# A change to a kernel

A Trainium2 kernel in raw Bass. Each change is traced through the code before it is run; then its result is given, and at the end why.

## The inputs

From the reference program:

~~~python
D_MODEL = 1024
BATCH = 1
SEQ = 256
DEPTH = 1
HEAD_DIM = 64
D_MIX = D_MODEL
MOBA_HEADS = (D_MIX // 2) // HEAD_DIM
NSA_HEADS = (D_MIX // 2) // HEAD_DIM
NSA_KV_GROUPS = 2
MOBA_BLOCK = 256
MOBA_TOPK = 3
MOBA_QCHUNK = 32
NSA_CMP_LEN = 32
NSA_CMP_STRIDE = 16
NSA_CMP_HIDDEN = 256
NSA_SLC_BLOCK = 64
NSA_SLC_TOPN = 16
NSA_WINDOW = 512
NSA_QCHUNK = 64
NSA_N_GATES = 3
REL_BUCKETS = 32
REL_MAX_EXACT = REL_BUCKETS // 2
REL_MAX_DIST = 128
N_BIAS_HEADS = MOBA_HEADS + NSA_HEADS
D_FF = 2816
RMS_EPS = 1e-6
PROJ_SIZES = (MOBA_HEADS * HEAD_DIM,) * 3 + (NSA_HEADS * HEAD_DIM,) + (NSA_KV_GROUPS * HEAD_DIM,) * 6 + (NSA_HEADS * NSA_N_GATES,)
D_IN_PROJ = sum(PROJ_SIZES)
PROJ_SPLITS = tuple(int(s) for s in np.cumsum(PROJ_SIZES)[:-1])
MIX_WIDTH = D_MODEL
PLE_DIM = 256
DA_WIDTH = MIX_WIDTH // 2
DA_HEADS = 4
DA_V_DIM = DA_WIDTH // DA_HEADS
DA_HEAD_DIM = DA_V_DIM // 2
ROT_DIM = DA_HEAD_DIM // 4
ROPE_THETA = 500000.0
Q_BLOCK = 128
HG_HEADS = 4
CHUNK = 64
def setup_inputs(seed=0):
    out = dict(first_inputs(seed))
    for name, value in second_inputs(seed + 1).items():
        if name != "x":
            out[name + "_2"] = value
    return out
def setup_inputs(seed=0):
    import zlib
    import numpy as np
    out = dict(_drawn_inputs(seed))
    spreads = {}
    factors = {'cmp_pos_k': 3.38,
     'lam_q1_2': 6.765,
     'lam_k1_2': 5.739,
     'lam_q2_2': 174.272,
     'hg_lb_gamma_2': 3.766,
     'hg_norm_g_2': 2.847,
     'ffn_conv_b_2': 6.377,
     'norm_ple_g_2': 21.254,
     'lam_k2_2': 64.0,
     'da_subln_g_2': 3.359,
     'norm_ffn_g_2': 2.862}
    for name, (base, spread) in spreads.items():
        noise = np.random.default_rng([zlib.crc32(name.encode()), seed]).standard_normal(out[name].shape)
        drawn = base * np.exp(spread * noise) if base else spread * noise
        out[name] = jnp.asarray(drawn.astype(out[name].dtype))
    for name, factor in factors.items():
        out[name] = (out[name] * factor).astype(out[name].dtype)
    return out
~~~

## The kernel

This version passes the check below. Parts that the changes do not touch are left out, as marked.

~~~python
import math
from contextlib import ExitStack
import numpy as np
import concourse.bass as bass
from concourse import mybir
F32 = mybir.dt.float32
F32R = mybir.dt.float32r
BF16 = mybir.dt.bfloat16
I32 = mybir.dt.int32
ALU = mybir.AluOpType
ACT = mybir.ActivationFunctionType
AX = mybir.AxisListType
P = 128
S = 256
M = S // P
D = 1024
KT = D // P
DFF = 2816
HID = 256
STEPS = DFF // HID
HD = 64
UNIT = 1024
RING = 6
# ... lines 24 to 33 left out
U_KW = U_FFN1 + 6 * STEPS
U_KC = U_KW + 4
U_QB = U_KC + 4
# ... lines 37 to 40 left out
U_VA = U_KA + 4
U_OUT1 = U_VA + 4
U_FFN2 = U_OUT1 + 8
U_IN2 = U_FFN2 + 6 * STEPS
U_OUT2 = U_IN2 + 32
# ... lines 46 to 59 left out
REV = 384
# ... lines 61 to 81 left out
def program(nc, t, out):
    ctx = ExitStack()
    with ctx:
# ... lines 85 to 87 left out
        def sem(name):
            if name not in sems:
                sems[name] = ctx.enter_context(nc.semaphore(name))
            return sems[name]
# ... lines 92 to 98 left out
        hhi = sb("h_hi", 2 * S, F32R)
        hlo = sb("h_lo", 2 * S, F32R)
        sg = sb("sg", 2 * HID)
        hb = sb("hb", M * 2 * HID)
# ... lines 103 to 111 left out
        bank = [ctx.enter_context(nc.psum_tensor(f"bank{i}", [P, 512], F32)) for i in range(8)]
        def av(off, shape, p0=0, np_=P, tensor=arena, row=ARENA):
            n = 1
            for s_ in shape:
                n *= s_
            dims, step = [], n
            for s_ in shape:
                step //= s_
                dims.append([step, s_])
            return bass.AP(tensor=tensor[:].tensor, offset=p0 * row + off, ap=[[row, np_]] + dims)
# ... lines 122 to 151 left out
        VBD = a1.take(512)
        CS = a1.take(240)
        CE = a1.take(240)
        CET = a1.take(256)
# ... lines 156 to 181 left out
        SS, MS, RSTD = 0, 2, 4
        NM, DEN, RC, CF = 8, 160, 208, 256
        GATES = 32
        RST8, LB, OML, LBT, LAM, LAMT = 304, 308, 316, 324, 340, 344
        COS, SIN, TRIG = 352, 368, 384
        DNM, DDEN, DRC, CW = 0, 448, 464, 496
        QSS, QMS, QR = 80, 96, 112
        CMX, CDEN, CRC, CCF = 80, 96, 112, 128
        def sm(off, n=1, p0=0, np_=P):
            return small[p0:p0 + np_, off:off + n]
# ... lines 192 to 199 left out
        def fills_at(s_):
            return s_ < 10 and s_ % 2 == 0
# ... lines 202 to 216 left out
        BLOCK1_COLS = {U_KW: 2560, U_KC: 2048, U_QB: 1536, U_QA: 0, U_KA: 512, U_VA: 1024}
# ... lines 218 to 223 stand in the diff
        def halves_of(tensor, row, off, h):
            return raw_ap(tensor, row, off, [[2 * h, 64 // h], [1, h]])
        def grown(base, pr, h):
            return raw_ap(arena, ARENA, base + pr * 512, [[1024 + h, 2], [2 * h, 256 // h], [1, h]])
        def growth(pr, h, keys):
            tensor, row, off = T_AT[h]
            nb = 1024 // h
            if keys:
# ... lines 232 to 238 stand in the diff
        def _(sp):
# ... lines 240 to 341 left out
        def _(pe):
# ... lines 343 to 348 left out
            def k_unit(slot, j, banks, w=512):
                wh = whi[:, slot * UNIT:(slot + 1) * UNIT].rearrange("p (k n) -> p k n", k=2)
                wl = wlo[:, slot * UNIT:(slot + 1) * UNIT].rearrange("p (k n) -> p k n", k=2)
                for m in range(M):
                    for kk in range(2):
                        k = 2 * j + kk
# ... lines 355 to 361 stand in the diff
                            pe.wait_ge(sem("xlo_done"), ready + 2 * m + j // 2 + 1)
# ... lines 363 to 367 left out
                        for kk in range(2):
                            k = 2 * j + kk
                            last = three(bank[banks[m]][:, 0:w], xT(xhi, k, m), xT(xlo, k, m),
                                         wh[:, kk, 0:w], wl[:, kk, 0:w], k == 0, k == KT - 1)
                        if m == M - 1:
# ... lines 373 to 378 stand in the diff
                wh = whi[:, slot * UNIT:(slot + 1) * UNIT]
                wl = wlo[:, slot * UNIT:(slot + 1) * UNIT]
                for m in range(M):
                    for n in range(2):
                        a = slice(kt * S + m * P, kt * S + (m + 1) * P)
                        c = slice(n * 512, (n + 1) * 512)
                        mm = three(bank[2 + 2 * m + n][:, :], hhi[:, a], hlo[:, a], wh[:, c], wl[:, c],
                                   first, stop)
# ... lines 387 to 397 stand in the diff
                                   wlo[:, o:o + 512], False, b == 1)
                    if ch < 3:
                        mm.then_inc(sem("acc_full"), 1)
                    else:
# ... lines 402 to 408 stand in the diff
                        for m in range(M):
                            src = hb[:, m * 512 + g * HID + kt * P:m * 512 + g * HID + (kt + 1) * P]
                            mm = pe.transpose(bank[6 + g][:, kt * S + m * P:kt * S + (m + 1) * P], src, ident)
                mm.then_inc(sem("t_full"), 1)
            def ffn(f, base, conv=False):
                n0 = STEPS * f
                def gate_up(i):
                    for j in range(4):
                        pe.wait_ge(sem("lo_done"), i * 6 + (base + 4 + j - 6 + 1))
                        if j == 0:
                            pe.wait_ge(sem("h_done"), i * 2 + 2 * n0)
                        k_unit((base + 4 + j) % RING, j, (0, 1))
                        if j == 0:
# ... lines 422 to 446 stand in the diff
                    ready(c)
# ... lines 448 to 454 left out
            def norm_chunk(n, c):
# ... lines 456 to 466 left out
            def kblock(u, banks, w=512, between=None):
                for j in range(4):
                    pe.wait_ge(sem("lo_done"), u + j + 1)
                    k_unit((u + j) % RING, j, banks, w)
                    if between:
                        between(j)
            def tgroup(g, src):
# ... lines 474 to 479 stand in the diff
                mm.then_inc(sem("tg_full"), 1)
# ... lines 481 to 493 left out
            pe.transpose(bank[4][:, 0:8], rows_a[0:8, :], ident[0:8, 0:8]).then_inc(sem("gain0_full"), 1)
# ... lines 495 to 511 stand in the diff
                if not fill:
# ... lines 513 to 516 left out
                if j == 0:
                    free01(3 + b)
# ... lines 519 to 523 left out
            for s_, base in ((0, U_CK), (1, U_CV)):
                pe.wait_ge(sem("z_done"), s_ + 1)
                for j in range(4):
                    u = base + j
                    pe.wait_ge(sem("lo_done"), u + 1)
                    for kk in range(4):
# ... lines 530 to 532 left out
                        last = three(bank[4 + s_][0:30, 0:256], hhi[:, zs], hlo[:, zs],
                                     whi[:, c:c + 256], wlo[:, c:c + 256], k == 0, k == 15)
                    last.then_inc(sem("w_used"), 1)
# ... lines 536 to 560 left out
            pe.wait_ge(sem("tg_done"), 6)
# ... lines 562 to 569 left out
            filler()
            filler()
            pe.wait_ge(sem("ce_done"), 1)
            for m in range(M):
                mm = pe.transpose(bank[6][0:120, m * P:(m + 1) * P], av(CE + m * 120, [120]), ident)
# ... lines 575 to 587 stand in the diff
                    pe.wait_ge(sem("tg_done"), 10)
# ... lines 589 to 627 left out
            def out_proj(base, nxt):
                kblock(base, (2, 4))
                def between(m, j):
# ... lines 631 to 637 stand in the diff
                pe.wait_ge(sem("rot_done") if p >= 4 else sem("pk_done"), 6 * (p - 3) if p >= 4 else 2 * (p + 1))
                if g >= 2:
                    pe.wait_ge(sem(f"t2_done{g % 2}"), g // 2)
                for q in range(2):
                    for m in range(M):
                        src = av(STG2 + STG2_AT[p] * 1024 + m * 512 + (2 * (g % 2) + q) * P, [P])
                        mm = pe.transpose(bank[2 + g % 2][:, q * S + m * P:q * S + (m + 1) * P], src, ident)
                mm.then_inc(sem("t2_full"), 1)
            def level(n):
# ... lines 647 to 652 stand in the diff
                elif L == 1:
                    pe.wait_ge(sem("hq_init"), 1)
                else:
                    pe.wait_ge(sem("grown_dve"), 2 * (L - 2) + pr + 1)
                    if pr == 1:
                        pe.wait_ge(sem("grown_pool"), L - 1)
                if L >= 2:
                    pe.wait_ge(sem("at_done"), 2 * (L - 2) + pr + 1)
# ... lines 661 to 678 left out
                        mm = pe.matmul(b[:, c:c + P], k, q, start=True, stop=True)
# ... lines 680 to 694 stand in the diff
            level(17)
# ... lines 696 to 710 left out
            def da_out(h):
                pe.wait_ge(sem("dw_done"), 2 * h + 2)
                if h == 0:
                    pe.wait_ge(sem("pk_done"), 16)
# ... lines 715 to 742 left out
            norm_turn(0, xg, o_ready2, sem("ot_full"), sem("olo_done"), 4)
# ... lines 744 to 749 stand in the diff
                    mm = pe.transpose(bank[0][:, k * S + m * P:k * S + (m + 1) * P],
# ... lines 751 to 761 left out
        def _(act):
            def split(v):
                if v >= UNITS:
                    return
                slot = v % RING
                act.wait_ge(sem(f"landed{slot}"), 32 * (v // RING + 1))
                if v >= RING:
                    act.wait_ge(sem("w_used"), v - RING + 1)
                act.activation(whi[:, slot * UNIT:(slot + 1) * UNIT], raw[:, slot * UNIT:(slot + 1) * UNIT],
                               ACT.Copy).then_inc(sem("hi_done"), 1)
            def split_step(base, i, j):
# ... lines 773 to 775 left out
                act.wait_ge(sem("w_used"), i * 6 + (v0 - RING + 1))
                act.activation(whi[:, slot * UNIT:(slot + 1) * UNIT], raw[:, slot * UNIT:(slot + 1) * UNIT],
                               ACT.Copy).then_inc(sem("hi_done"), 1)
            def norm_hi(n, chunks=range(4)):
                for c in chunks:
                    act.wait_ge(sem("xg_done"), 4 * n + c + 1)
                    act.activation(chunk_T(xhi, c), chunk_T(xg, c), ACT.Copy).then_inc(sem("xhi_done"), 1)
            def stats(n, src):
                for m in range(M):
                    if 2 * n + m:
                        act.wait_ge(sem("ss_done"), 2 * n + m)
                    act.activation(junk[:, :], src[:, m * D:(m + 1) * D], ACT.Square,
                                   accum_out=sm(SS + m)).then_inc(sem("ss_done"), 1)
                act.wait_ge(sem("ms_done"), 2 * n + 2)
                act.activation(sm(RSTD, 2), sm(MS, 2), ACT.Sqrt).then_inc(sem("rstd_done"), 1)
                act.wait_ge(sem("rstd_done"), n + 1)
# ... lines 792 to 798 stand in the diff
                    for m in range(M):
                        act.activation(sg[:, m * HID:(m + 1) * HID], bank[m][:, 0:HID], ACT.Silu,
                                       scale=sm(RSTD + m)).then_inc(sem("silu_done"), 1)
                def h_hi(i):
                    act.wait_ge(sem("t_full"), i + n0)
                    act.activation(hhi[:, :], bank[6][:, :], ACT.Copy).then_inc(sem("hhi_done"), 1)
                def conv_mid(i):
                    act.wait_ge(sem("t_full"), i + n0)
                    act.wait_ge(sem("cw_done"), i + 0)
                    for b in range(2):
                        act.activation(cv[:, b * S:(b + 1) * S], bank[6][:, b * S:(b + 1) * S], ACT.Identity,
                                       scale=sm(CW + 2 + b), bias=sm(CW + 6 + b)).then_inc(sem("mid_done"), 1)
                def conv_gelu(i):
                    act.wait_ge(sem("taps_done"), i * 4)
                    act.activation(sg[:, :], cv[:, :], ACT.Gelu).then_inc(sem("gelu_done"), 1)
                def conv_hi(i):
                    act.wait_ge(sem("hm_done"), i + 0)
                    act.activation(hhi[:, :], cv[:, :], ACT.Copy).then_inc(sem("hhi_done"), 1)
                def step(i):
# ... lines 818 to 824 left out
                    else:
                        h_hi(i)
                        split_step(base, i, 1)
                        split_step(base, i, 2)
# ... lines 829 to 846 stand in the diff
            for m in range(M):
                act.wait_ge(sem(f"x_in{m}"), 16)
# ... lines 849 to 857 stand in the diff
# ... lines 858 to 862 left out
            def staged(p, u_end, cols=None):
# ... lines 864 to 875 stand in the diff
                    act.activation(av(STG, [6, 2, HD]), dup(b, 0, 6), ACT.Copy, scale=r).then_inc(sem("pj_done"), 1)
                elif p == 7:
                    act.activation(av(VA, [512]), b[:, :], ACT.Copy, scale=r).then_inc(sem("pj_done"), 1)
                else:
                    act.activation(av(STG, [512]), b[:, :], ACT.Copy, scale=r).then_inc(sem("pj_done"), 1)
# ... lines 881 to 887 stand in the diff
                split(u + 3 + RING)
            for s_, u in ((0, U_CK), (1, U_CV)):
                for j in range(4):
                    split(u + j + RING)
                if s_ == 0:
# ... lines 893 to 898 stand in the diff
            def exp(a):
                for m, (lo_, n) in enumerate(((0, P), (P, S))):
# ... lines 901 to 904 left out
                    act.activation(av(EX + o, [n]), av(SC + o, [n]), ACT.Exp, scale=-1.0,
                                   bias=sm(NM + 2 * (a % 2) + m),
                                   accum_out=sm(DEN + 2 * a + m)).then_inc(sem("exp_done"), 1)
            def pt_copy(a):
                act.wait_ge(sem("pt_full"), a + 1)
                if a >= 2:
                    act.wait_ge(sem("pv_full"), a - 1)
                act.activation(av(PT + (a % 2) * REV, [REV]), bank[6 + a % 2][:, 0:REV], ACT.Copy
                               ).then_inc(sem("pt_done"), 1)
            fill = [(b, u + j, j) for b, u in ((5, U_QA), (6, U_KA), (7, U_VA)) for j in range(4)]
            def filler():
                p, u, j = fill.pop(0)
                if j == 3:
                    staged(p, u + 1)
                split(u + RING)
# ... lines 920 to 922 left out
            for ht in range(2):
                act.activation(av(HIDV + 120 * ht, [2, 4, N_CMP]),
                               raw_ap(bank[7], 512, 30 * ht, [[N_CMP, 2], [0, 4], [1, N_CMP]]),
                               ACT.Copy).then_inc(sem("hidv_done"), 1)
            filler()
            filler()
            filler()
# ... lines 930 to 945 stand in the diff
                act.wait_ge(sem("ot_full"), c + 1)
                act.activation(chunk_T(xhi, c), bank4(6 + c % 2), ACT.Copy).then_inc(sem("ohi_done"), 1)
            def out_proj(base, nrm, st):
# ... lines 949 to 958 stand in the diff
            norm_hi(3)
            for b in range(2):
                split(U_FFN2 + 6 * STEPS - 2 + b + RING)
            stats(3, x)
            act.wait_ge(sem("nx_ready"), 16)
            stats(4, x)
            def staged2(p):
                u_end = U_IN2 + 4 * p + 4
                act.wait_ge(sem("w_used"), u_end)
                if STG2_FREE.get(p, 0):
                    act.wait_ge(sem("t2_full"), STG2_FREE[p])
                if p == 7:
                    for m in range(M):
                        act.activation(av(HGS + 512 * m, [512]), bank[m][:, :], ACT.Silu, scale=sm(RSTD + m)
                                       ).then_inc(sem("pk_done"), 1)
                    return
# ... lines 975 to 981 stand in the diff
                act.wait_ge(sem("t2_full"), g + 1)
                act.activation(av(TA + (1024 if fwd else 0) + (g % 2) * 512, [512]), bank[2 + g % 2][:, :],
                               ACT.Sigmoid).then_inc(sem("sig_done"), 1)
                act.activation(av(HK + (0 if fwd else 1024) + (g % 2) * 512, [512]), bank[2 + g % 2][:, :],
                               ACT.Sigmoid, scale=-1.0).then_inc(sem(f"t2_done{g % 2}"), 1)
            for p in range(8):
                for j in range(4):
# ... lines 989 to 996 stand in the diff
# ... lines 997 to 1002 left out
            for h in range(4):
# ... lines 1004 to 1007 left out
                act.activation(av(DWT, [512]), bank[h % 2][:, :], ACT.Copy).then_inc(sem("dwt_done"), 1)
# ... lines 1009 to 1015 left out
            for c in range(4):
                act.wait_ge(sem("ot_full"), 4 + c + 1)
                act.activation(chunk_T(xhi, c), bank4(6 + c % 2), ACT.Copy).then_inc(sem("ohi_done"), 1)
# ... lines 1019 to 1022 left out
            act.activation(hhi[:, :], bank[0][:, :], ACT.Copy).then_inc(sem("phi_done"), 1)
# ... lines 1024 to 1028 left out
            for n in range(2):
                if n == 0:
                    act.wait_ge(sem("w_used"), U_GATE + 4)
                for m in range(M):
                    if n == 1:
                        act.wait_ge(sem("tile0_full") if m == 0 else sem("w_used"), TILE0_ALL if m == 0 else UNITS)
                    act.activation(av(STG2 + 512 * (2 * n + m), [512]), bank[(0, 6)[n] + m][:, :], ACT.Sigmoid,
                                   scale=sm(RSTD + m)).then_inc(sem("gate_done"), 1)
# ... lines 1037 to 1044 left out
        def _(dve):
            def split(v):
                if v >= UNITS:
                    return
                s_ = slice((v % RING) * UNIT, (v % RING + 1) * UNIT)
                dve.wait_ge(sem("hi_done"), v + 1)
                dve.tensor_tensor(wlo[:, s_], raw[:, s_], whi[:, s_].bitcast(F32), ALU.subtract
                                  ).then_inc(sem("lo_done"), 1)
# ... lines 1053 to 1058 left out
            def scaled(n, gain, c):
                dve.wait_ge(sem("nt_full"), 4 * n + c + 1)
                g = cols_a[:, gain + 4 * (c % 2):gain + 4 * (c % 2) + 4].unsqueeze(2).to_broadcast([P, 4, P])
                dve.tensor_tensor(chunk_T(xg, c), bank4(6 + c % 2), g, ALU.mult).then_inc(sem("xg_done"), 1)
            def norm_x(n, gain, update):
# ... lines 1064 to 1067 left out
                scaled(n, gain, 3)
            def out_proj(base, n, gain):
                update = add_proj(base)
                for j in range(4):
                    split(base + j + RING)
                update(0)
                update(1)
# ... lines 1075 to 1086 stand in the diff
                dve.wait_ge(sem("ms_done"), 2 * n + 1)
                dve.reciprocal(sm(MS, 2), sm(MS, 2)).then_inc(sem("ms_done"), 1)
# ... lines 1089 to 1102 stand in the diff
                                                 ALU.mult, ALU.mult).then_inc(sem("h_done"), 1)
                def h_lo(i):
                    dve.wait_ge(sem("hhi_done"), i + n0)
                    dve.tensor_tensor(hlo[:, :], bank[6][:, :], hhi[:, :].bitcast(F32), ALU.subtract
                                      ).then_inc(sem("hlo_done"), 1)
                def conv_weights(i):
                    dve.wait_ge(sem("hlo_done"), i + (n0 - 1))
# ... lines 1110 to 1123 left out
                def conv_mul(i):
                    dve.wait_ge(sem("gelu_done"), i + 0)
                    dve.tensor_tensor(cv[:, :], sg[:, :], bank[7][:, :], ALU.mult).then_inc(sem("hm_done"), 1)
                def conv_lo(i):
                    dve.wait_ge(sem("hhi_done"), i + n0)
                    dve.tensor_tensor(hlo[:, :], cv[:, :], hhi[:, :].bitcast(F32), ALU.subtract
                                      ).then_inc(sem("hlo_done"), 1)
                def step(i):
# ... lines 1132 to 1139 left out
                    else:
                        split_step(base, i, 0)
                        h_lo(i)
                        split_step(base, i, 1)
                        split_step(base, i, 2)
# ... lines 1145 to 1153 stand in the diff
                with dve.Fori(1, STEPS) as i:
                    step(i)
                if conv:
                    conv_weights(STEPS)
# ... lines 1158 to 1165 stand in the diff
                        dve.wait_ge(sem("acc_full"), 3 * f + c + 1)
                    else:
                        dve.wait_ge(sem("w_used"), base + 6 * STEPS)
                    dve.scalar_tensor_tensor(x_chunk(c), bank[2 + c][:, :], half, x_chunk(c), ALU.mult, ALU.add
                                             ).then_inc(sem("nx_ready"), 1)
                return update
            def add_proj(base):
                def update(c):
                    if c == 1:
                        dve.wait_ge(sem("tile0_full"), TILE0_OUT[base])
                    else:
                        dve.wait_ge(sem("w_used"), base + 4 * (c % 2) + 4)
                    dve.tensor_tensor(x_chunk(c), bank[2 + c][:, :], x_chunk(c), ALU.add
                                      ).then_inc(sem("nx_ready"), 1)
# ... lines 1180 to 1205 left out
            def small_values():
# ... lines 1207 to 1226 left out
                dve.tensor_scalar(kk, kk, ROUND, None, ALU.subtract).then_inc(sem("trig"), 1)
# ... lines 1228 to 1238 left out
            def small_values_end():
# ... lines 1240 to 1250 left out
                dve.tensor_tensor(sm(LAM), sm(LAMT + 1), sm(LAMT), ALU.subtract).then_inc(sem("lamt"), 1)
                chain("lamt", 3)
# ... lines 1253 to 1268 stand in the diff
                elif p == 1:
# ... lines 1270 to 1275 left out
            def tg(g):
                dve.wait_ge(sem("tg_full"), g + 1)
                dve.tensor_copy(av(T_DEST[g], [512]), bank[2 + g % 2][:, :]).then_inc(sem("tg_done"), 1)
            def z(s_):
                dve.wait_ge(sem("tg_done"), 2 + s_)
# ... lines 1281 to 1291 left out
            def filler():
                p, u, j = fill.pop(0)
                if j == 3:
                    staged(p, u + 1)
                split(u + RING)
                if p > 5 and j < 2:
                    tg(6 + 2 * (p - 6) + j)
            for j in range(3):
# ... lines 1300 to 1318 stand in the diff
            split(U_QB + 3 + RING)
# ... lines 1320 to 1374 left out
            def o_out(a):
                dve.wait_ge(sem("pv_full"), a + 1)
                b = bank[6 + a % 2]
                if a < 16:
# ... lines 1379 to 1382 left out
                    for m in range(M):
                        o = xg[:, m * D + 512 + h * HD:m * D + 512 + (h + 1) * HD]
                        last = dve.scalar_tensor_tensor(o, b[:, REV + m * HD:REV + (m + 1) * HD],
                                                        sm(CF + 2 * a + m), o, ALU.mult, ALU.add)
                    last.then_inc(sem("o_done"), 1)
# ... lines 1388 to 1394 left out
            filler()
            filler()
# ... lines 1397 to 1399 left out
            dve.tensor_scalar(sm(CDEN, 16), sm(CDEN, 16), 0.5, None, ALU.max).then_inc(sem("cd"), 1)
# ... lines 1401 to 1427 stand in the diff
                    small_values_end()
            for c in range(4):
                dve.wait_ge(sem("ohi_done"), c + 1)
                dve.tensor_tensor(chunk_T(xlo, c), bank4(6 + c % 2), chunk_T(xhi, c).bitcast(F32), ALU.subtract
                                  ).then_inc(sem("olo_done"), 1)
            out_proj(U_OUT1, 2, R_GAIN + 16)
# ... lines 1434 to 1444 left out
            dve.tensor_copy(sm(RST8, 2), sm(RSTD, 2)).then_inc(sem("rst8_done"), 1)
            rstd(4)
            dve.wait_ge(sem("rst8_done"), 1)
            dve.tensor_tensor(sm(RSTD, 2), sm(RSTD, 2), sm(RST8, 2), ALU.mult).then_inc(sem("rst8_done"), 1)
            dve.wait_ge(sem("rst8_done"), 2)
            dve.tensor_scalar(sm(RST8, 2), sm(RSTD, 2), HD ** -0.5, None, ALU.mult).then_inc(sem("rst8_done"), 1)
            def staged2(p):
                if p == 7:
                    return
                dve.wait_ge(sem("w_used"), U_IN2 + 4 * p + 4)
                if STG2_FREE.get(p, 0):
                    dve.wait_ge(sem("t2_full"), STG2_FREE[p])
# ... lines 1457 to 1463 stand in the diff
                o = {0: QT0, 1: QT0 + 512, 6: DQT, 7: DQT + 512, 8: DKT, 9: DKT + 512}[g]
                dve.tensor_copy(av(o, [512]), bank[2 + g % 2][:, :]).then_inc(sem(f"t2_done{g % 2}"), 1)
            def forget(g):
                z = 0 if g < 4 else 1
                dve.wait_ge(sem("sig_done"), g - 1)
                for q in range(2):
                    hd = 2 * (g % 2) + q
                    o = av(TA + (1024 if z == 0 else 0) + hd * S, [S])
                    dve.tensor_scalar(o, o, sm(OML + 4 * z + hd), sm(LB + 4 * z + hd), ALU.mult, ALU.add
                                      ).then_inc(sem("f_done"), 1)
# ... lines 1474 to 1490 left out
            def level(n):
                L, pr = divmod(n, 2)
# ... lines 1493 to 1495 left out
                if 1 <= L <= 7:
# ... lines 1497 to 1500 left out
                    if L >= 2:
                        dve.wait_ge(sem("grown_dve"), 2 * (L - 2) + pr + 1)
# ... lines 1503 to 1518 left out
                else:
                    dve.tensor_copy(raw_ap(arena, ARENA, AT + pr * 1024 + P, [[512, 2], [P, 2], [1, P]]), data
                                    ).then_inc(sem("at_done"), 1)
            for p in range(8):
                for j in range(4):
# ... lines 1524 to 1534 stand in the diff
            level(16)
# ... lines 1536 to 1677 left out
                pool.wait_ge(sem("pk_done"), 2 * (p + 1))
# ... lines 1679 to 1705 left out
                pool.wait_ge(sem("pk_done"), 15 + m)
# ... lines 1707 to 1738 left out
~~~

## The check

Each version is built for the chip and then run in the instruction-level simulator with its race detector on. The run must end, and the outputs must be finite and agree with the reference within bounds. A version can fail by a data race, a semaphore race, a deadlock, NaN or inf, wrong values, a read of memory that it has not written, or a refusal by the build. The simulator fills memory that was never written with NaN and refuses most reads of bytes that still belong to an earlier tile. The race detector takes semaphore waits and drains, with what follows from them, as order. Queue order serves between TensorE's matmuls and transposes, except in the row-tile case below; on another engine it does not order a compute instruction's write after an earlier compute instruction's read, whatever the distance. It also counts as data races, when nothing orders them, two engines on one PSUM bank and 32-partition quadrant, reads included; two matmuls from different row tiles of one tiling mode into one bank and quadrant; and two Pool instructions in which different Q7 cores both read or both write the same 16 partitions, the cores being counted from each operand's start partition. A wait on an engine's compute instruction covers its earlier compute instructions. Most reads of SBUF or PSUM bytes last written under another tensor's name are refused, padding included.

## Change 1, to the kernel above

~~~diff
--- before.py
+++ after.py
@@ -218,6 +218,7 @@
         def x_chunk(c):
             m, n = divmod(c, 2)
             return x[:, m * D + n * 512:m * D + n * 512 + 512]
+        BANKS2 = [(4, 5) if p_ in (1, 3) else (0, 1) for p_ in range(8)]
         T2_FIRST = {0: 0, 1: 2, 2: 4, 4: 6, 5: 8}
         STG2_AT = {0: 0, 1: 1, 2: 0, 4: 1, 5: 0}
         STG2_FREE = {0: 0, 1: 0, 2: 2, 4: 4, 5: 6}
@@ -232,7 +233,7 @@
                 return raw_ap(tensor, row, off + nb + pr * 512 // h + 1, [[-(nb + 1), 2], [2, 256 // h], [0, h]])
             return raw_ap(tensor, row, off + pr * 512 // h + 1, [[nb - 1, 2], [2, 256 // h], [0, h]])
         ROW_LOADS = 11
-        TILE0_OUT, TILE0_ALL = {U_OUT1: 3, U_OUT2: 6}, 8
+        TILE0_FFN, TILE0_OUT, TILE0_ALL = (1, 4, 7), {U_OUT1: 3, U_OUT2: 6}, 8
         NX_BASE = {1: 0, 2: 4, 3: 8, 4: 16, 5: 20}
         block = ctx.enter_context(nc.Block())
         @block.sync
@@ -355,7 +356,7 @@
                         last = three(bank[banks[m]][:, 0:w], xT(xhi, k, m), xT(xlo, k, m),
                                      wh[:, kk, 0:w], wl[:, kk, 0:w], k == 0, k == KT - 1)
                 last.then_inc(sem("w_used"), 1)
-            def tile_passes(u, banks, w=512, ready=None, slots=None, between=None):
+            def tile_passes(u, banks, w=512, ready=None, nrm=None, between=None):
                 for m in range(M):
                     for j in range(4):
                         if ready is not None and j % 2 == 0:
@@ -373,6 +374,8 @@
                             last.then_inc(sem("w_used"), 1)
                         elif j == 3:
                             last.then_inc(sem("tile0_full"), 1)
+                        if nrm is not None and (m, j) == (0, 0):
+                            norm_chunk(nrm, 3)
                         if between:
                             between(m, j)
             def down_unit(slot, kt, first, stop=False):
@@ -387,11 +390,16 @@
                 mm.then_inc(sem("w_used"), 1)
             def down_last(f, base, nxt):
                 u = base + 6 * STEPS - 2
-                pe.wait_ge(sem("hlo_done"), STEPS * (f + 1))
                 pe.wait_ge(sem("lo_done"), u + 2)
+                if f < 2:
+                    pe.wait_ge(sem("hlo_half"), f + 1)
+                else:
+                    pe.wait_ge(sem("hlo_done"), STEPS * (f + 1))
                 for ch in range(4):
                     m, n = divmod(ch, 2)
                     for b in range(2):
+                        if f < 2 and (ch, b) == (0, 1):
+                            pe.wait_ge(sem("hlo_done"), STEPS * (f + 1))
                         o = ((u + b) % RING) * UNIT + n * 512
                         a = slice(b * S + m * P, b * S + (m + 1) * P)
                         mm = three(bank[2 + ch][:, :], hhi[:, a], hlo[:, a], whi[:, o:o + 512],
@@ -402,7 +410,6 @@
                         mm.then_inc(sem("w_used"), 2)
                     if ch >= 1:
                         norm_chunk(nxt, ch - 1)
-                norm_chunk(nxt, 3)
             def turn(f, conv):
                 for g in range(2 if conv else 1):
                     for kt in range(2):
@@ -422,25 +429,27 @@
                             if not (isinstance(i, int) and i == 1 and f == 0):
                                 pe.wait_ge(sem("hlo_done"), i + (n0 - 1))
                             turn(f, conv)
-                def down(i, first=False):
+                def down(i, first=False, last=False):
                     for b in range(2):
                         if b == 0:
                             pe.wait_ge(sem("hlo_done"), i + n0)
                         pe.wait_ge(sem("lo_done"), i * 6 + (base + 4 + 4 + b - 6 + 1))
                         down_unit((base + 8 + b) % RING, b, first and b == 0)
+                        if last and b == 0:
+                            pe.wait_ge(sem("h_done"), 2 * n0 + 2 * STEPS)
+                            turn(f, conv)
                 if f > 0:
                     pe.wait_ge(sem("h_done"), 2 * n0)
-                tile_passes(base, (0, 1), ready=4 * {0: 0, 1: 2, 2: 4}[f])
+                tile_passes(base, (0, 1), ready=(0, 8, 16)[f], nrm=(None, 2, 4)[f])
                 if f == 0:
                     columns()
                 gate_up(1)
                 down(1, first=True)
-                with pe.Fori(2, STEPS) as i:
+                with pe.Fori(2, STEPS - 1) as i:
                     gate_up(i)
                     down(i)
-                pe.wait_ge(sem("h_done"), 2 * n0 + 2 * STEPS)
-                pe.wait_ge(sem("hlo_done"), n0 + STEPS - 1)
-                turn(f, conv)
+                gate_up(STEPS - 1)
+                down(STEPS - 1, last=True)
                 down_last(f, base, (1, 3, 5)[f])
             def norm_turn(nrm, src, ready, full, free, count):
                 for c in range(4):
@@ -474,6 +483,8 @@
                 pe.wait_ge(sem("pj_done"), STG_AFTER[g])
                 if g >= 2:
                     pe.wait_ge(sem("tg_done"), g - 1)
+                if g == 8:
+                    pe.wait_ge(sem("ocmp_done"), 2)
                 for q in range(2):
                     for m in range(M):
                         mm = pe.transpose(bank[2 + g % 2][:, q * S + m * P:q * S + (m + 1) * P], src(m, q), ident)
@@ -495,17 +506,16 @@
             for c in range(4):
                 norm_chunk(0, c)
             ffn(0, U_FFN1)
-            tile_passes(U_KW, (0, 1), 280, ready=4)
+            tile_passes(U_KW, (0, 1), 280, ready=4, nrm=1)
             def stg_tile(m, q):
                 return av(STG + m * 768 + q * P, [P])
             def free01(n):
                 pe.wait_ge(sem("pj_done"), 2 * n)
+            kblock(U_KC, (4, 5), between=lambda j: tgroup(0, stg_tile) if j == 2 else None)
             free01(1)
-            kblock(U_KC, (0, 1), between=lambda j: tgroup(0, stg_tile) if j == 0 else None)
-            free01(2)
             def after_kc(j):
-                if j < 3:
-                    tgroup(1 + j, lambda m, q: stg_tile(m, 2 * j + q))
+                if j >= 1:
+                    tgroup(j, lambda m, q: stg_tile(m, 2 * j - 2 + q))
             kblock(U_QB, (0, 1), between=after_kc)
             fill = list(range(12))
             def filler():
@@ -575,13 +585,12 @@
             mm.then_inc(sem("cmp_full"), 1)
             filler()
             pe.wait_ge(sem("cet_done"), 1)
+            pe.wait_ge(sem("tg_done"), 8)
             for m in range(M):
-                mm = pe.matmul(bank[5 + 2 * m][:, :], av(CET + m * P, [P], 0, 120), av(VBD, [512], 0, 120),
+                mm = pe.matmul(bank[2 + m][:, :], av(CET + m * P, [P], 0, 120), av(VBD, [512], 0, 120),
                                start=True, stop=True)
             mm.then_inc(sem("cmp_full"), 1)
             def scores(a):
-                if a == 0:
-                    pe.wait_ge(sem("ocmp_done"), 2)
                 if a >= 2:
                     pe.wait_ge(sem("ttr_done"), 2 * (a - 1))
                 if a == 16:
@@ -631,7 +640,6 @@
                     if (m, j) in ((0, 2), (1, 0), (1, 1)):
                         norm_chunk(nxt, {(0, 2): 0, (1, 0): 1, (1, 1): 2}[m, j])
                 tile_passes(base + 4, (3, 5), between=between)
-                norm_chunk(nxt, 3)
             out_proj(U_OUT1, 2)
             ffn(1, U_FFN2)
             def tgroup2(g, p):
@@ -647,6 +655,8 @@
                 L, pr = divmod(n, 2)
                 b = bank[4 + 2 * (L % 2) + pr]
                 if L == 0:
+                    if pr == 0:
+                        pe.wait_ge(sem("pk_done"), 8)
                     pe.wait_ge(sem("ksum_done"), 1)
                     pe.wait_ge(sem("t2_done0"), 1)
                     pe.wait_ge(sem("t2_done1"), 1)
@@ -680,15 +690,16 @@
                 mm.then_inc(sem("lv_full"), 1)
             for p in range(8):
                 if p == 0:
-                    tile_passes(U_IN2, (0, 1), ready=12)
+                    tile_passes(U_IN2, (0, 1), ready=12, nrm=3)
                     continue
-                pe.wait_ge(sem("pk_done"), 2 * p)
+                if p >= 2:
+                    pe.wait_ge(sem("pk_done"), 2 * (p if p >= 5 else p - 1))
                 for j in range(4):
                     u = U_IN2 + 4 * p + j
                     pe.wait_ge(sem("lo_done"), u + 1)
-                    k_unit(u % RING, j, (0, 1))
-                    if j < 2 and p - 1 in T2_FIRST:
-                        tgroup2(T2_FIRST[p - 1] + j, p - 1)
+                    k_unit(u % RING, j, BANKS2[p])
+                    if j >= 2 and p - 1 in T2_FIRST:
+                        tgroup2(T2_FIRST[p - 1] + j - 2, p - 1)
                     if p >= 4:
                         level(4 * (p - 4) + j)
             level(16)
@@ -744,6 +755,7 @@
             pe.wait_ge(sem("olo_done"), 8)
             out_proj(U_OUT2, 4)
             ffn(2, U_FFN3, conv=True)
+            norm_chunk(5, 3)
             pe.wait_ge(sem("p_in"), 16 * M)
             for k in range(2):
                 for m in range(M):
@@ -792,7 +804,7 @@
             def ffn(f, base, nrm, conv=False):
                 n0 = STEPS * f
                 def halves(i):
-                    act.wait_ge(sem("w_used"), i * 6 + (base + 2) if not isinstance(i, int) else 6 * i + base + (4 if i == 0 else 2))
+                    act.wait_ge(sem("w_used"), i * 6 + (base + 2))
                     if conv:
                         act.activation(hb[:, 0:512], bank[0][:, :], ACT.Copy, scale=sm(RSTD)).then_inc(sem("h_done"), 1)
                         return
@@ -829,18 +841,33 @@
                     halves(i)
                     for j in range(3, 6):
                         split_step(base, i, j)
+                act.wait_ge(sem("tile0_full"), TILE0_FFN[f])
+                if conv:
+                    act.activation(hb[:, 0:512], bank[0][:, :], ACT.Copy, scale=sm(RSTD)).then_inc(sem("h_done"), 1)
+                else:
+                    act.activation(sg[:, 0:HID], bank[0][:, 0:HID], ACT.Silu, scale=sm(RSTD)).then_inc(sem("silu_done"), 1)
                 for j in range(3):
                     split(base + j + RING)
-                halves(0)
+                if not conv:
+                    act.wait_ge(sem("w_used"), base + 4)
+                    act.activation(sg[:, HID:2 * HID], bank[1][:, 0:HID], ACT.Silu,
+                                   scale=sm(RSTD + 1)).then_inc(sem("silu_done"), 1)
                 split(base + 3 + RING)
                 with act.Fori(1, STEPS) as i:
                     step(i)
                 if conv:
                     conv_mid(STEPS)
                     conv_gelu(STEPS)
+                    act.wait_ge(sem("w_used"), base + 6 * STEPS - 2)
                     conv_hi(STEPS)
-                else:
-                    h_hi(STEPS)
+                    return
+                act.wait_ge(sem("t_full"), n0 + STEPS)
+                for kt in range(2):
+                    if kt:
+                        act.wait_ge(sem("w_used"), base + 6 * STEPS - 2)
+                        act.wait_ge(sem("hlo_half"), f + 1)
+                    act.activation(hhi[:, kt * S:(kt + 1) * S], bank[6][:, kt * S:(kt + 1) * S], ACT.Copy
+                                   ).then_inc(sem("hhi_done" if kt else "hhi_half"), 1)
             norm_hi(0)
             for v in range(RING):
                 split(v)
@@ -849,9 +876,9 @@
             stats(0, x)
             ffn(0, U_FFN1, 0)
             norm_hi(1)
+            stats(1, x)
             for b in range(2):
                 split(U_FFN1 + 6 * STEPS - 2 + b + RING)
-            stats(1, x)
             def small_functions():
                 act.wait_ge(sem("pre_exp"), 1)
                 act.activation(sm(LBT, 16), sm(LBT, 16), ACT.Exp).then_inc(sem("exp_pre"), 1)
@@ -864,12 +891,10 @@
                 if STG_FREE.get(p, 0):
                     act.wait_ge(sem("tg_full"), STG_FREE[p])
                 act.wait_ge(sem("w_used"), u_end)
-                r, b = sm(RSTD), bank[0]
+                r, b = sm(RSTD), bank[4 if p == 1 else 0]
                 if p == 0:
                     act.activation(av(VW, [P]), b[:, 128:256], ACT.Copy, scale=r)
-                    for m in range(M):
-                        act.activation(sm(GATES + 24 * m, 24), bank[m][:, 256:280], ACT.Sigmoid,
-                                       scale=sm(RSTD + m)).then_inc(sem("gates_done"), 1)
+                    act.activation(sm(GATES, 24), b[:, 256:280], ACT.Copy, scale=r).then_inc(sem("gates_raw"), 1)
                     act.activation(av(STG, [2, 2, HD]), dup(b, 0, 2), ACT.Copy, scale=r).then_inc(sem("pj_done"), 1)
                 elif p == 1:
                     act.activation(av(VS, [P]), b[:, 384:512], ACT.Copy, scale=r)
@@ -881,7 +906,7 @@
             for p, u in ((0, U_KW), (1, U_KC), (2, U_QB)):
                 for j in range(3):
                     split(u + j + RING)
-                    if p == 2 and j == 1:
+                    if p == 2 and j == 2:
                         act.wait_ge(sem("zf_done"), 2)
                         act.activation(hhi[:, 0:480], av(Z, [480]), ACT.Copy).then_inc(sem("zhi_done"), 1)
                 staged(p, u + 4)
@@ -893,6 +918,8 @@
                     act.wait_ge(sem("zf_done"), 4)
                     act.wait_ge(sem("w_used"), U_CV)
                     act.activation(hhi[:, 0:480], av(Z + 480, [480]), ACT.Copy).then_inc(sem("zhi_done"), 1)
+                    act.wait_ge(sem("gates_raw"), 2)
+                    act.activation(sm(GATES, 48), sm(GATES, 48), ACT.Sigmoid).then_inc(sem("gates_done"), 1)
                 act.wait_ge(sem("w_used"), u + 4)
                 act.activation(av(EX + 256 * s_, [256], 0, 30), bank[4 + s_][0:30, 0:256], ACT.Silu
                                ).then_inc(sem("hid_done"), 1)
@@ -930,16 +957,16 @@
             act.wait_ge(sem("cs_done"), 1)
             act.activation(av(CE, [240]), av(CS, [240]), ACT.Exp, scale=HD ** -0.5).then_inc(sem("ce_done"), 1)
             filler()
-            filler()
             act.wait_ge(sem("cmp_full"), 4)
             act.activation(av(CET, [S], 0, 120), bank[6][0:120, 0:S], ACT.Copy).then_inc(sem("cet_done"), 1)
+            filler()
             for s_ in range(24 + 1):
                 if s_ < 24:
                     exp(s_)
+                if 1 <= s_:
+                    pt_copy(s_ - 1)
                 if fills_at(s_):
                     filler()
-                if 1 <= s_:
-                    pt_copy(s_ - 1)
                 if s_ == 17:
                     small_functions()
             for c in range(4):
@@ -949,10 +976,12 @@
                 for j in range(4):
                     split(base + j + RING)
                 norm_hi(nrm, (0, 1))
-                for j in range(4, 7):
+                split(base + 4 + RING)
+                norm_hi(nrm, (2,))
+                split(base + 5 + RING)
+                norm_hi(nrm, (3,))
+                for j in (6, 7):
                     split(base + j + RING)
-                norm_hi(nrm, (2, 3))
-                split(base + 7 + RING)
                 stats(st, x)
             out_proj(U_OUT1, 2, 2)
             ffn(1, U_FFN2, 2)
@@ -975,7 +1004,7 @@
                 o = {3: HV, 6: DV}[p] if p in (3, 6) else STG2 + 1024 * STG2_AT[p]
                 if p in (0, 4):
                     act.wait_ge(sem("rst8_done"), 2 if p == 0 else 3)
-                act.activation(av(o, [512]), bank[0][:, :], ACT.Copy, scale=sm(RST8 if p == 4 else RSTD)
+                act.activation(av(o, [512]), bank[BANKS2[p][0]][:, :], ACT.Copy, scale=sm(RST8 if p == 4 else RSTD)
                                ).then_inc(sem("pk_done"), 1)
             def sigmoids(g):
                 fwd = g < 4
@@ -989,8 +1018,8 @@
                     if j == 3:
                         staged2(p)
                     split(U_IN2 + 4 * p + j + RING)
-                    if j < 2 and p in (2, 3):
-                        sigmoids(2 * (p - 1) + j)
+                    if j >= 2 and p in (2, 3):
+                        sigmoids(2 * (p - 1) + j - 2)
             def da_exp(h):
                 for i in range(2):
                     act.wait_ge(sem("dnm_done"), 2 * h + i + 1)
@@ -1075,12 +1104,13 @@
                 scaled(n, gain, 0)
                 update(2)
                 scaled(n, gain, 1)
-                for j in range(4, 7):
+                split(base + 4 + RING)
+                scaled(n, gain, 2)
+                split(base + 5 + RING)
+                update(3)
+                scaled(n, gain, 3)
+                for j in (6, 7):
                     split(base + j + RING)
-                update(3)
-                scaled(n, gain, 2)
-                scaled(n, gain, 3)
-                split(base + 7 + RING)
             def rstd(n):
                 dve.wait_ge(sem("ss_done"), 2 * n + 2)
                 dve.tensor_scalar(sm(MS, 2), sm(SS, 2), 1.0 / D, EPS, ALU.mult, ALU.add).then_inc(sem("ms_done"), 1)
@@ -1089,14 +1119,13 @@
                 dve.wait_ge(sem("rstd_done"), n + 1)
             def ffn(f, base, nrm, conv=False):
                 n0 = STEPS * f
-                def halves(i):
+                def halves(i, tiles=range(M)):
                     if conv:
-                        dve.wait_ge(sem("w_used"), i * 6 + (base + 2) if not isinstance(i, int)
-                                    else 6 * i + base + (4 if i == 0 else 2))
+                        dve.wait_ge(sem("w_used"), base + 4 if isinstance(i, int) else i * 6 + (base + 2))
                         dve.tensor_scalar(hb[:, 512:1024], bank[1][:, :], sm(RSTD + 1), None, ALU.mult
                                           ).then_inc(sem("h_done"), 1)
                         return
-                    for m in range(M):
+                    for m in tiles:
                         dve.wait_ge(sem("silu_done"), i * 2 + (2 * n0 + m + 1))
                         dve.scalar_tensor_tensor(hb[:, m * 512:m * 512 + HID], bank[m][:, HID:2 * HID],
                                                  sm(RSTD + m), sg[:, m * HID:(m + 1) * HID],
@@ -1145,9 +1174,11 @@
                     halves(i)
                     for j in range(3, 6):
                         split_step(base, i, j)
+                if not conv:
+                    halves(0, (0,))
                 for j in range(3):
                     split(base + j + RING)
-                halves(0)
+                halves(0, (1,))
                 split(base + 3 + RING)
                 if f == 0:
                     columns()
@@ -1158,8 +1189,12 @@
                     conv_taps(STEPS)
                     conv_mul(STEPS)
                     conv_lo(STEPS)
-                else:
-                    h_lo(STEPS)
+                    return
+                for kt in range(2):
+                    dve.wait_ge(sem("hhi_done" if kt else "hhi_half"), n0 + STEPS if kt else f + 1)
+                    dve.tensor_tensor(hlo[:, kt * S:(kt + 1) * S], bank[6][:, kt * S:(kt + 1) * S],
+                                      hhi[:, kt * S:(kt + 1) * S].bitcast(F32), ALU.subtract
+                                      ).then_inc(sem("hlo_done" if kt else "hlo_half"), 1)
             def add_ffn(f, base, half=0.5):
                 def update(c):
                     if c < 3:
@@ -1253,16 +1288,16 @@
                 dve.tensor_scalar(sm(LAM), sm(LAM), LAMBDA_INIT, None, ALU.subtract).then_inc(sem("lam_done"), 1)
             ffn(0, U_FFN1, 0)
             norm_x(1, R_GAIN + 8, add_ffn(0, U_FFN1))
+            rstd(1)
             for b in range(2):
                 split(U_FFN1 + 6 * STEPS - 2 + b + RING)
-            rstd(1)
             def staged(p, u_end):
                 if STG_FREE.get(p, 0):
                     dve.wait_ge(sem("tg_full"), STG_FREE[p])
                 dve.wait_ge(sem("w_used"), u_end)
-                r, b = sm(RSTD + 1), bank[1]
+                r, b = sm(RSTD + 1), bank[5 if p == 1 else 1]
                 if p == 0:
-                    dve.wait_ge(sem("gates_done"), 2)
+                    dve.tensor_scalar(sm(GATES + 24, 24), b[:, 256:280], r, None, ALU.mult).then_inc(sem("gates_raw"), 1)
                     dve.tensor_scalar(av(VW + P, [P]), b[:, 128:256], r, None, ALU.mult)
                     dve.tensor_scalar(av(STG + 768, [2, 2, HD]), dup(b, 0, 2), r, None, ALU.mult
                                       ).then_inc(sem("pj_done"), 1)
@@ -1300,19 +1335,18 @@
                 split(U_KW + j + RING)
             staged(0, U_KW + 4)
             split(U_KW + 3 + RING)
-            split(U_KC + RING)
+            for j in range(3):
+                split(U_KC + j + RING)
             tg(0)
-            split(U_KC + 1 + RING)
-            split(U_KC + 2 + RING)
             staged(1, U_KC + 4)
             split(U_KC + 3 + RING)
             split(U_QB + RING)
+            split(U_QB + 1 + RING)
             tg(1)
             z(0)
-            split(U_QB + 1 + RING)
+            split(U_QB + 2 + RING)
             tg(2)
             z_lo(0)
-            split(U_QB + 2 + RING)
             tg(3)
             z(1)
             staged(2, U_QB + 4)
@@ -1401,27 +1435,27 @@
             dve.wait_ge(sem("cd"), 2)
             dve.reciprocal(sm(CRC, 16), sm(CDEN, 16)).then_inc(sem("cd"), 1)
             dve.wait_ge(sem("cd"), 3)
-            dve.wait_ge(sem("gates_done"), 2)
+            dve.wait_ge(sem("gates_done"), 1)
             dve.tensor_tensor(sm(CCF, 16), sm(CRC, 16), raw_ap(small, 512, GATES, [[3, 16]]), ALU.mult
                               ).then_inc(sem("cd"), 1)
             dve.wait_ge(sem("cd"), 4)
-            filler()
             dve.wait_ge(sem("cmp_full"), 5)
             for m in range(M):
                 dve.tensor_tensor(raw_ap(xg, 2 * D, m * D + 512, [[HD, 8], [1, HD]]),
-                                  bank[5 + 2 * m][:, :].rearrange("p (h d) -> p h d", h=8),
+                                  bank[2 + m][:, :].rearrange("p (h d) -> p h d", h=8),
                                   raw_ap(small, 512, CCF + 8 * m, [[1, 8], [0, HD]]), ALU.mult
                                   ).then_inc(sem("ocmp_done"), 1)
+            filler()
             dve.wait_ge(sem("ocmp_done"), 2)
             for s_ in range(24 + 2):
                 if s_ < 24:
                     ttr(s_)
-                if fills_at(s_):
-                    filler()
                 if 1 <= s_ <= 24:
                     coef(s_ - 1)
                 if s_ >= 2:
                     o_out(s_ - 2)
+                if fills_at(s_):
+                    filler()
                 if s_ == 16:
                     small_values()
                 if s_ == 18:
@@ -1457,7 +1491,7 @@
                 o = {3: HV, 6: DV}[p] + 512 if p in (3, 6) else STG2 + 1024 * STG2_AT[p] + 512
                 if p == 4:
                     dve.wait_ge(sem("rst8_done"), 3)
-                dve.tensor_scalar(av(o, [512]), bank[1][:, :], sm(RST8 + 1 if p == 4 else RSTD + 1), None, ALU.mult
+                dve.tensor_scalar(av(o, [512]), bank[BANKS2[p][1]][:, :], sm(RST8 + 1 if p == 4 else RSTD + 1), None, ALU.mult
                                   ).then_inc(sem("pk_done"), 1)
             def turned2(g):
                 dve.wait_ge(sem("t2_full"), g + 1)
@@ -1524,11 +1558,11 @@
                     if j == 3:
                         staged2(p)
                     split(U_IN2 + 4 * p + j + RING)
-                    if j < 2 and p in (1, 5, 6):
-                        turned2(T2_FIRST[p - 1] + j)
-                    if j < 2 and p in (2, 3):
-                        forget(2 * (p - 1) + j)
-                    if (p, j) == (3, 2):
+                    if j >= 2 and p in (1, 5, 6):
+                        turned2(T2_FIRST[p - 1] + j - 2)
+                    if j >= 2 and p in (2, 3):
+                        forget(2 * (p - 1) + j - 2)
+                    if (p, j) == (3, 3):
                         hg_prepare()
                     if p >= 4:
                         level(4 * (p - 4) + j)
~~~

### Trace

1. Hunks in order.
- BANKS2: p 1 and 3 of block two go to banks 4,5. TILE0_FFN = (1,4,7). `tile_passes` gains `nrm`, issuing chunk 3 of a norm after pass (0,0).
- `down_last`: `hlo_half` for f<2, chunk 3 removed. `down(..., last)` puts the last `turn` between b=0 and b=1; the loop becomes `Fori(2, STEPS - 1)`.
- `tgroup(8)` waits `ocmp_done`. U_KC goes to banks 4,5, transposes move. The compressed output moves to banks 2,3, `scores(0)` loses its wait.
- `level(0)` waits `pk_done` 8. The p loop waits less. `tgroup2` moves to j 2,3.
- ACT: early tile-0 halves, halved hhi, gates through `gates_raw`, filler and split moves. DVE mirrors these.

2. Trip count. ACT runs `Fori(1, STEPS)` and then handles STEPS, so the end is exclusive. PE now does 1, the loop 2..9, then `gate_up(10)` and `down(10, last=True)`: ten steps, as before. Slots are taken modulo RING=6, so integer i changes nothing.

3. Last turn. It waits `h_done` 2*n0+22; steps 0..10 give 22. Is bank 6 free? `down(10)` b=0 waits `hlo_done` 10+n0, so the DVE read of bank 6 is over. Can ACT overwrite hhi under b=1? Half 0 follows `t_full`, whose turn is after b=0. Half 1 waits `w_used` base+64: four units, then 6*10, make base+64 exactly after b=1. That closes it.

4. Bank 6 read by two engines. ACT kt=0, DVE kt=0 (`hhi_half` f+1), ACT kt=1 (`hlo_half` f+1), DVE kt=1 (`hhi_done` n0+11): strictly alternating. `hhi_done` and `hlo_done` still gain 11 per ffn. hlo half 0 is overwritten only after `hhi_half`, itself after b=0. In the conv case hhi waits `w_used` base+64 and hlo follows `hhi_done`.

5. Can this hang? Step 10 splits base+64..69. The last needs `w_used` base+64, so b=1, which needs `lo_done` base+64 (unit base+63, step 9) and, before it, halves(10), which ACT runs before its splits 3..5. No cycle. `down_last` waits `lo_done` u+2 = base+66, split at j=1.

6. Chunk 3. Norms 1,2,3,4 go to U_KW, ffn1, U_IN2, ffn2; norm 5 is explicit. The first read of chunk 3 is m=1, j=2, waiting `ready+4`. Pass (0,0) for U_KW needs unit base+66, split in step 10, and chunk 0. DVE reaches `scaled(n,3)` without waiting on later passes. In `out_proj` the old xhi chunk 3 was last read at (1,3), before this transpose, so the overwrite is ordered. The new split(base+10) needs `w_used` base+5, reached at (1,0); split(base+11) needs base+6, reached at (1,1). Neither waits for chunk 3. The waits inside `norm_chunk` are left out.

7. Early halves. `tile0_full` runs ffn0=1, U_KW=2, OUT1=3, ffn1=4, U_IN2=5, OUT2=6, ffn2=7. TILE0_FFN matches. ACT reads bank 0 while PE writes bank 1. `silu_done` for m=0 is 2*n0+1, for m=1 2*n0+2. In the conv case DVE calls `halves(0,(1,))` once, giving one `h_done` beside ACT's one. DVE stalls before its splits, but units base..base+3 were split earlier, so pass m=0 can end.

8. U_KC on banks 4,5. Their last reads, updates 2 and 3, precede chunk 3's transpose. The question is whether `free01(1)`, `pj_done` 2, can be met by ACT p0 plus ACT p1. ACT p1 waits `w_used` U_KC+4, and PE issues tgroup(0), which waits STG_AFTER[0], at j=2. That value is left out; its source is the p0 staging of both tiles, so 2 fits. With it the count is unambiguous. tgroup(1) at j=1 of U_QB does the same for 4. Each engine's staged(1) selects the new bank.

9. DVE order there: splits KC+6..8, tg(0), staged(1), KC+9, QB+6, QB+7, tg(1), z(0), QB+8, tg(2), z_lo(0), tg(3). QB+8 needs `w_used` QB+3, PE j=2, after tgroup(1), which needs only `pj_done`. tgroup(3) needs `tg_done` 2, already given by tg(1). ACT's Z copy follows split j=2 and precedes z_lo(0). It flows.

10. Gates. ACT writes 24 columns, DVE the other 24, each adding one to `gates_raw`; ACT waits 2, runs one Sigmoid on 48, adds one. DVE waits `gates_done` 1. Columns 32..79 stop before CMX=80. Any other `gates_done` wait would be in left-out lines.

11. Banks 2,3 for the compressed output. PE waits `tg_done` 8. `fills_at` gives five fillers in the score loop, leaving seven of twelve before it. DVE's seventh now follows ocmp, so six come first, and index 5 is (p=6, j=1), tg(7). ACT likewise has six before `cmp_full` 4, and PE signals that before its own seventh. So 8 is reachable. tgroup(8) waits `ocmp_done` 2; scores no longer meet DVE, since the output left banks 5 and 7. Bank 6 is covered by `cet_done`.

12. Score-loop fillers follow pt_copy and o_out. At s=2 DVE waits `pv_full` 1. Could PE be blocked by a filler? Its index 8 needs `pj_done` 10 from staged(6), done in ACT and DVE at s=0, before those waits. Index 9 needs `tg_done` 8. No cycle appears; the PE loop itself is left out.

13. Block two. p=1 writes banks 4,5 after chunk 3. p=2 waits `pk_done` 2: at p=1, j=2 tgroup2(0) already waited 2, before ACT p1 could pass `w_used` U_IN2+8. p=3 needs p1: 4. p=4 needs p2: 6, and tgroup2 at p=3, j=2 already waited 6 ahead of ACT p3. level(0) writes bank 4 after `pk_done` 8, before ACT p4 can increment. p≥5 keeps 2*p.

14. Transposes at j≥2. STG2_FREE 2,4,6 are met at p=1,2,3. tgroup2(4) needs `t2_done0` 2, from sigmoids(2) at p=2. DVE at (3,3) runs forget(5) before hg_prepare, and level(0) at p=4 needs ksum afterwards. PE, ACT and DVE moved alike.

15. New operands are slices of existing fp32/fp32r tensors on ACT and DVE, both of which reach PSUM. No new memory and three small semaphores.

16. Weighing: every traced hazard meets a wait with a matching number. The riskiest new access is ACT's write of hhi's second half under `down(10)` b=1, closed by `act.wait_ge(sem("w_used"), base + 6 * STEPS - 2)`; next are banks 4,5 under level(0), closed by `pk_done` 8. Residual risk lies in left-out lines. The forecast is a pass.

Verdict before the run: it passes the check (chance of passing: 82 in 100).

### Result

The version passed the check.

## Why change 1 passed

A near version failed with a data race:

~~~text
PsumBankConflict: PSUM bank conflict (core 0): DVE READ(bank6) and the earlier Activation READ(bank6) both use PSUM bank 6, partitions 0-31, and nothing orders them: the earlier instruction is Activation instruction #111 and engine DVE is only synchronized with Activation instructions through #110.
Prior Instruction I-3958 : ACT Activation wait:S[w_used]>=64 out=[dt.float32r@h_hi_set+256:[[512, 128], [1, 256]]] in=[dt.float32@bank6_set+256:[[512, 128], [1, 256]], 0, 1, 0] func=ActivationFunctionType.Copy  update:S[hhi_done]++1
[cut]
~~~

From that version to this one:

~~~diff
--- before.py
+++ after.py
@@ -866,4 +866,5 @@
                     if kt:
                         act.wait_ge(sem("w_used"), base + 6 * STEPS - 2)
+                        act.wait_ge(sem("hlo_half"), f + 1)
                     act.activation(hhi[:, kt * S:(kt + 1) * S], bank[6][:, kt * S:(kt + 1) * S], ACT.Copy
                                    ).then_inc(sem("hhi_done" if kt else "hhi_half"), 1)
~~~

The easiest place to break is bank 6 at the end of the first two ffn calls. The old `h_hi(STEPS)` and `h_lo(STEPS)` each read the whole bank once, ordered by `hhi_done`. Now ACT and DVE each read it in two halves, so DVE's first subtraction can meet ACT's second copy. The deciding rule is in the task's check and the PSUM page: two engines on one bank and quadrant collide, even read against read and at disjoint columns.

The line that keeps it right is `act.wait_ge(sem("hlo_half"), f + 1)`. DVE raises `hlo_half` when its `kt` 0 read completes, and its `kt` 1 read waits `hhi_done`, so the four reads alternate.

The near version lacks only that line. Its message names the ACT copy `in=[dt.float32@bank6_set+256...` waiting `w_used` >= 64, instruction #111, while DVE is synchronized only through #110, likely the `kt` 0 copy that raises `hhi_half`. The 64 is `base + 6 * STEPS - 2` with base 0. It covers PE's use of `hhi` (4 units plus 6*10) and says nothing about DVE's read. The message does not print the DVE instruction; it is likely the `kt` 0 subtraction. On trn2 the PSUM page reports such read pairs raising `PSUM_COLLISION`; this kernel was not run on a chip.

The trace in hindsight. The forecast was right. Step 4 decided it: it listed the four bank 6 reads in order with `hlo_half` f+1 between DVE's first and ACT's second, the very link whose absence raced in the near version. Recounted: 4+60=64 units, 11 `hhi_done` per ffn, `tile0_full` 1, 4, 7, five loop fillers, `pk_done` 2, 4, 6, 8. Step 6 rested on the left-out `norm_chunk` waits, step 8 on the unprinted `STG_AFTER`, and steps 11 and 12 on left-out filler calls and the PE score loop. The pass settles those doubts for the simulator only.

To carry over. When whole-bank PSUM reads by two engines are split into pipelined halves, check that each read waits for the other engine's read just before it (the second reader's first half for the first reader's first, the first reader's second half for the second reader's first half, and the second reader's second half for the first reader's second), because disjoint columns of one bank still conflict and a wait on the destination buffer's consumer does not cover the other engine's read of the source bank unless that consumer had itself waited for that read.
